# A change to a kernel

A Trainium2 kernel in raw Bass. Each change is traced through the code before it is run; then its result is given, and at the end why.

## The inputs

From the reference program:

~~~python
D_MODEL = 1024
BATCH = 1
SEQ = 256
DEPTH = 1
N_MEM = 256
EPS = 1e-6
NEG = -1e30
A_HEADS = 16
A_HEAD_DIM = 64
A_WIDTH = A_HEADS * A_HEAD_DIM
MOBA_BLOCK = 256
MOBA_TOPK = 3
MOBA_Q_CHUNK = 32
ROPE_THETA = 10000.0
B_HEADS = 8
B_KEY_DIM = 128
B_VAL_DIM = D_MODEL // B_HEADS
B_KEY_WIDTH = B_HEADS * B_KEY_DIM
B_VAL_WIDTH = B_HEADS * B_VAL_DIM
HGRN_CHUNK = 64
X_HEADS = 4
X_HEAD_DIM = D_MODEL // X_HEADS
FFN_HIDDEN = ((8 * D_MODEL + 3 * 256 - 1) // (3 * 256)) * 256
IN_WIDTHS = (A_WIDTH, A_WIDTH, A_WIDTH, B_KEY_WIDTH, B_KEY_WIDTH, B_VAL_WIDTH, B_VAL_WIDTH, D_MODEL, D_MODEL)
IN_WIDTH = A_WIDTH * 3 + B_KEY_WIDTH * 2 + B_VAL_WIDTH * 2 + D_MODEL * 2
DEPTH_2 = 2
CTX_LEN = 256
GRID_W = 64
N_MIXERS = 2
N_LAYERS_A = (DEPTH_2 + 1) // 2
N_LAYERS_B = DEPTH_2 // 2
BRANCH_WIDTH = D_MODEL
DA_HEAD_DIM = 64
DA_HEADS = BRANCH_WIDTH // (2 * DA_HEAD_DIM)
DA_QK_WIDTH = DA_HEADS * 2 * DA_HEAD_DIM
DA_IN_WIDTH = 2 * DA_QK_WIDTH + 2 * BRANCH_WIDTH
def setup_inputs(seed=0):
    out = dict(first_inputs(seed))
    for name, value in second_inputs(seed + 1).items():
        if name != "x":
            out[name + "_2"] = value
    return out
def setup_inputs(seed=0):
    import zlib
    import numpy as np
    out = dict(_drawn_inputs(seed))
    spreads = {}
    factors = {'norm_mix_g': 5.298,
     'hgrn_lb_logits': 2.695,
     'hgrn_norm_g': 7.691,
     'norm_x_g': 8.0,
     'norm_mem_g': 8.0,
     'norm_ffn_g': 3.948,
     'final_norm_g': 2.808,
     'ada_b_2': 2.678,
     'post_g_2': 2.721,
     'a_subln_g_2': 3.35,
     'b_qk_g_2': 8.0}
    for name, (base, spread) in spreads.items():
        noise = np.random.default_rng([zlib.crc32(name.encode()), seed]).standard_normal(out[name].shape)
        drawn = base * np.exp(spread * noise) if base else spread * noise
        out[name] = __import__('jax').numpy.asarray(drawn.astype(out[name].dtype))
    for name, factor in factors.items():
        out[name] = (out[name] * factor).astype(out[name].dtype)
    return out
~~~

## The kernel

This version passes the check below. Parts that the changes do not touch are left out, as marked.

~~~python
import math
from contextlib import ExitStack
import numpy as np
import concourse.bass as bass
from concourse import mybir
F32 = mybir.dt.float32
F32R = mybir.dt.float32r
I32 = mybir.dt.int32
U32 = mybir.dt.uint32
ALU = mybir.AluOpType
ACT = mybir.ActivationFunctionType
AX_X = mybir.AxisListType.X
P = 128
T = 256
D = 1024
DT = D // P
EPS = 1e-6
NEG = -1e30
FFN = 2816
FT = FFN // P
A_HEADS, A_HD = 16, 64
B_HEADS = 8
X_HEADS, X_HD = 4, 256
DA_HEADS, DA_HD = 8, 64
GQ_HEADS, GQ_KV, GQ_HD = 8, 2, 128
LAM_INIT = 0.8 - 0.6 * math.exp(-0.3 * 0)
ADA_TILES = 48
ADA_GROUPS = 3
LEVELS = 7
TWO_PI = 2 * math.pi
PI_A = 6.28125
PI_B = float(np.float32(int((TWO_PI - PI_A) * 2 ** 20) / 2 ** 20))
PI_C = TWO_PI - PI_A - PI_B
ROUND = 1.5 * 2 ** 23
PI_F = 3.1415925
COLS = {}
# ... lines 37 to 42 left out
NCOLS = _at
RAW, HL, LOOK = 7, 4, 3
NLIN = 3
def program(nc, dram, out_dram):
    ctx = ExitStack()
    with ctx:
        base = 16512
        SLAB = DT * T * 4
        at = [base]
        def place(name, shape, dt=F32, offset=None):
            n = int(np.prod(shape[1:])) * 4
            if offset is None:
                offset = at[0]
                at[0] += (n + 31) // 32 * 32
            return nc.alloc_sbuf_tensor_at(name, shape, dt, offset=offset)
# ... lines 58 to 60 left out
        slab0 = at[0]
        at[0] += 14 * SLAB
        def slab(name, i, shape, dt=F32, extra=0):
            return place(name, [P] + shape, dt, slab0 + i * SLAB + extra)
        probs = place("probs", [P, 4, 512])
        probsT = place("probsT", [P, 2, 512])
# ... lines 67 to 72 left out
        mhalf = place("mhalf", [P, 1])
        ident = place("ident", [P, P])
        ones = place("ones", [P, P])
        causal = place("causal", [P, 2 * P])
# ... lines 77 to 84 left out
        lamt = place("lamt", [P, 6])
        coef = place("coef", [P, 4, 8])
        assert at[0] <= 229368, at[0]
        xT = slab("xT", 0, [DT, T])
        XH, XL = slab("XH", 1, [DT, T], F32R), slab("XL", 2, [DT, T], F32R)
        Q, K = slab("Q", 3, [DT, T]), slab("K", 4, [DT, T])
        V = slab("V", 5, [2, D])
        qb, fb, og = slab("qb", 6, [DT, T]), slab("fb", 7, [DT, T]), slab("og", 9, [DT, T])
        ib = slab("ib", 8, [2, D])
        ga, gb = slab("ga", 10, [DT, T]), slab("gb", 11, [DT, T])
        AH, AL = slab("AH", 12, [DT, T], F32R), slab("AL", 13, [DT, T], F32R)
        memT = slab("memT", 0, [DT, T])
        MH, ML = slab("MH", 1, [DT, T], F32R), slab("ML", 2, [DT, T], F32R)
        kh = slab("kh", 3, [DT, T])
        decF, decB = slab("decF", 4, [4, T]), slab("decB", 4, [4, T], F32, SLAB // 2)
        qk = [slab("qk0", 5, [2, 4, T]), slab("qk1", 12, [2, 4, T])]
        KX, VX = slab("KX", 13, [DT, T]), slab("VX", 0, [2, D])
        HH, HLo = slab("HH", 7, [DT, T], F32R), slab("HLo", 8, [DT, T], F32R)
        GH, GL = slab("GH", 1, [DT, T], F32R), slab("GL", 2, [DT, T], F32R)
        hres = slab("hres", 3, [DT, T])
        NH, NL = slab("NH", 5, [DT, T], F32R), slab("NL", 6, [DT, T], F32R)
        QX = slab("QX", 7, [DT, T])
        CH, CL = slab("CH", 8, [DT, T], F32R), slab("CL", 9, [DT, T], F32R)
        FH, FL = slab("FH", 7, [FT, T], F32R), slab("FL", 10, [FT, T], F32R)
        X2, XC = slab("X2", 0, [DT, T]), slab("XC", 1, [DT, T])
        WH, WL = slab("WH", 12, [2, DT, T], F32R), slab("WL", 3, [2, DT, T], F32R)
        silu_c = slab("silu_c", 2, [DT, 32])
        adaT = slab("adaT", 0, [512])
        wideT = [slab("wideT0", 2, [4, 512]), slab("wideT1", 5, [4, 512])]
        Q2, K2 = slab("Q2", 10, [DT, 2 * T]), slab("K2", 8, [DT, 2 * T])
        V2 = slab("V2", 6, [4, D])
        ZH, ZL = slab("ZH", 8, [DT, 2 * T], F32R), slab("ZL", 6, [DT, 2 * T], F32R)
        Y2 = slab("Y2", 12, [DT, 2 * T])
        QB = slab("QB", 10, [DT, T])
        KB = slab("KB", 11, [GQ_KV, 2 * T])
        VB = slab("VB", 11, [4, GQ_KV * GQ_HD], F32, SLAB // 2)
        BH, BL = slab("BH", 8, [DT, T], F32R), slab("BL", 9, [DT, T], F32R)
        YB = slab("YB", 12, [DT, T])
        W3H, W3L = slab("W3H", 6, [2, DT, T], F32R), slab("W3L", 3, [2, DT, T], F32R)
        def psum(name):
            return ctx.enter_context(nc.psum_tensor(name, [P, 512], F32))
        lin = [psum(f"lin{i}") for i in range(NLIN)]
        sc_bank = [psum("score0"), psum("score1")]
        pt_bank, o_bank, sum_bank = psum("pt_bank"), psum("o_bank"), psum("sum_bank")
        da_banks = [sc_bank[0], sc_bank[1], lin[1], lin[2]]
        ada_bank = [sc_bank[0], sc_bank[1], pt_bank]
        hg_banks = [(sc_bank[0], sc_bank[1]), (pt_bank, o_bank)]
        def sem(name):
            return ctx.enter_context(nc.semaphore(name))
        w_landed = [sem(f"w_landed{i}") for i in range(RAW)]
        w_hi_ready, w_lo_ready = sem("w_hi_ready"), sem("w_lo_ready")
        w_used = sem("w_used")
        c_in, c_ready = sem("c_in"), sem("c_ready")
        ada_used, ada_out, ada_turned, ada_ready = (sem(n) for n in ("ada_used", "ada_out", "ada_turned", "ada_ready"))
        lin_out = [sem(f"lin_out{i}") for i in range(NLIN)]
        cols_in = sem("cols_in")
# ... lines 141 to 164 left out
        def col(name, i=0):
            return cols[:, COLS[name][0] + i:COLS[name][0] + i + 1]
        def colr(name):
            a, n = COLS[name]
            return cols[:, a:a + n]
# ... lines 170 to 179 left out
        def evac_pending():
            while pending:
                steps.append(("evac", pending.pop(0)))
        def lin_step(stage, t, kts, feat, op, width, evac, kind="split", part=None):
            pieces = []
            for tt in ([t] if feat else [t, t + 1]):
                k = 0
                while k < kts and part != 1:
                    n = min(DT, kts - k)
                    tile = {"stage": stage, "t": tt, "k": k, "n": n, "kind": kind, "i": len(tiles)}
                    tile["s"] = n_split[0]
                    n_split[0] += 1
                    tiles.append(tile)
                    pieces.append(tile)
                    k += n
            g = n_lin[0]
            n_lin[0] += 1
            stage_last[stage] = g
            slot = len(rot_uses)
            if evac[0] == "silu":
                rot_uses.append(("lin", g + 1))
                n_gate[0] += 1
            elif evac[0] == "zgate":
                n_z[0] += 1
                rot_uses.append(("z", n_z[0]))
            if part == 0:
                n_half[0] += 1
            pos = n_split[0]
            s = {"g": g, "pieces": pieces, "feat": feat, "op": op, "w": width, "evac": evac, "part": part,
                 "t": t, "stage": stage, "pos": pos, "kind": kind, "kts": kts, "half": n_half[0],
                 "slot": slot, "z": n_z[0], "gate": n_gate[0], "first_slot": None if feat or kind != "split" else (pos - 2) % HL}
            assert feat or (pos % 2 == 0)
            if evac[0] == "qk3":
                s["sq"] = new_sq(evac[3], 0, None, width // P, 1)
                lin_sq[0] = s["sq"]
            s["later"] = defer[0]
            steps.append(("lin", s))
            lin_of[stage, t] = g
            if defer[0]:
                pending.append(s)
        def operand(H, L, wide=False, ops=None):
            return {"H": H, "L": L, "wide": wide, "ops": ops}
        def new_norm(n_in, W):
            n = n_norm[0]
            n_norm[0] += 1
            return {"n": n, "inv": 1.0 / n_in, "w": W}
        def new_sq(N, k, src, tts, K):
            m = n_sq[0]
            n_sq[0] += 1
            N["m"] = n_sq[0]
            return {"N": N, "k": k, "src": src, "tts": tts, "K": K, "m": m}
        def sq_step(N, k, src, K=DT, after=None, kind="sq"):
            s = new_sq(N, k, src, N["w"] // P, K)
            s["after"] = after
            s["pos"] = n_split[0]
            if kind == "sq":
                steps.append(("sq", s))
                return
            if k:
                steps.append(("sqmm", N["late"]))
            N["late"] = s
            steps.append(("sqa", s))
        def rt_step(N):
            if "late" in N:
                steps.append(("sqmm", N["late"]))
            steps.append(("rt", {"N": N, "n": N["n"], "tts": N["w"] // P}))
        def bc_step(N):
            N["r"] = n_bc[0]
            n_bc[0] += 1
            steps.append(("bc", {"N": N, "n": N["n"], "r": N["r"], "tts": N["w"] // P, "w": N["w"]}))
        def bc_with(N):
            lin_s = steps[-1][1]
            bc_step(N)
            lin_s["bc"] = steps.pop()[1]
        def gain_step(k, src, gain, H, L, after=None):
            n_op[0] += 1
            n_hi[0] += 1
            steps.append(("gain", {"k": k, "src": src, "gain": gain, "H": H, "L": L, "after": after, "op": n_op[0],
                                   "hi": n_hi[0], "pos": n_split[0]}))
        def shift_step(N, layer, st, src, H, L):
            first = n_op[0]
            n_op[0] += DT
            n_hi[0] += DT
            steps.append(("shift", {"N": N, "layer": layer, "st": st, "src": src, "H": H, "L": L, "op0": first,
                                    "hi0": n_hi[0] - DT, "u0": n_u[0], "pos": n_split[0]}))
            n_u[0] += DT
        def post_step(N, layer, st, y, res, k):
            n_res[0] += 1
            steps.append(("post", {"N": N, "layer": layer, "st": st, "y": y, "res": res, "k": k, "res_n": n_res[0]}))
            return n_res[0]
# ... lines 270 to 275 left out
        def rope_step(dst, halves, cos, sin, after_g=None, after_res=None):
            steps.append(("rope", {"r": n_rope[0], "dst": dst, "half": halves, "cos": cos, "sin": sin,
                                   "after_g": after_g, "after_res": after_res, "slot": len(rot_uses)}))
            n_rope[0] += 1
            rot_uses.append(("rope", n_rope[0]))
        ada_at = [0]
        def ada_some(k):
            for _ in range(k):
                g, kt = divmod(ada_at[0], DT)
                if g == ADA_GROUPS:
                    return
                ada_at[0] += 1
                pair = []
                for half in range(2):
                    n = 2 * DT * g + 2 * kt + half
                    tile = {"stage": "ada", "t": n, "k": 0, "n": DT, "kind": "ada", "i": len(tiles), "a": n}
                    tiles.append(tile)
                    pair.append(tile)
                steps.append(("adamm", {"g": g, "k": kt, "pair": pair, "stream": pair[1]["i"] + 1}))
                if kt == DT - 1:
                    steps.append(("adaout", {"g": g}))
        def ada_turn(g):
            steps.append(("adaturn", {"g": g}))
        def attention(new_units, fill):
# ... lines 300 to 338 left out
        NX = new_norm(D, T)
# ... lines 340 to 345 left out
        XW = operand(XH, XL, ops=ops)
        def feat8(stage, op, evac, width=T, kts=DT, fill=None):
            for t in range(8):
                lin_step(stage, t, kts, True, op, width, evac)
                if fill:
                    fill(t)
# ... lines 352 to 390 left out
        def fill_w():
            for _ in range(3):
                if todo:
                    n, t, ev, feat = todo.pop(0)
                    lin_step(n, t, DT, feat, XW, T, ev)
                    if n == "og_b" and t == 7:
                        steps.append(("gates", {"g": n_lin[0] - 1, "sig": [fb], "silu": [qb, og]}))
        attention([head_a(h) for h in range(A_HEADS)], fill_w)
# ... lines 399 to 403 left out
        NM = new_norm(D, T)
# ... lines 405 to 414 left out
        MW = operand(MH, ML, ops=ops)
        kv = [("k_x", t, ("R", KX, NM), True) for t in range(8)] + [("v_x", t, ("tok", VX, t, NM), False) for t in range(0, 8, 2)]
        ROUNDS = LEVELS + 2
        def hform(i):
            steps.append(("hform", {"grp": i // ROUNDS, "r": i % ROUNDS, "i": i}))
        def hg_norm(pr):
            N = new_norm(P, 512)
            sq_step(N, 0, qb[:, 2 * pr:2 * pr + 2, :], 1, ("hg", 2 * (pr // 2) + 2))
            hg_norms.append(N)
            rt_step(N)
# ... lines 425 to 427 left out
        for i in range(2 * ROUNDS):
# ... lines 429 to 432 left out
            if kv:
                n, t, ev, feat = kv.pop(0)
                lin_step(n, t, DT, feat, MW, T, ev)
                if n == "k_x" and t == 0:
                    bc_with(NM)
            if i % ROUNDS == ROUNDS - 1:
# ... lines 439 to 456 left out
        def residual(stage, op, kts, gain, H, L, beside=None, ada_each=0):
            N = new_norm(D, T)
            ops = []
            for t in range(8):
                ada_some(ada_each)
                lin_step(stage, t, kts, True, op, T, ("add", hres))
                if t == 0 and beside:
                    beside()
                sq_step(N, t, hres[:, t, :], DT, ("g", lin_of[stage, t]), "late")
                if gain:
                    gain_step(t, hres[:, t, :], gain, H[:, t, :], L[:, t, :], ("g", n_lin[0] - 1))
                    ops.append(n_op[0])
            rt_step(N)
            return N, operand(H, L, ops=ops) if gain else None
# ... lines 471 to 473 left out
        def q_x():
            lin_step("q_x", q_todo.pop(0), DT, True, op3, T, ("R", QX, N3))
        q_x()
        bc_with(N3)
        for _ in range(3):
            q_x()
        def head_x(h):
            u = {"segs": [(0, 256, None), (256, 256, None)], "scale": X_HD ** -0.5, "rt": None, "need_q": 2 * h + 1,
                 "mm": [(s * 256, 256, QX[:, 2 * h + k, s * 128:s * 128 + 128], KX[:, 2 * h + k, :], k == 0, k == 1)
                        for s in range(2) for k in range(2)]}
            pv = []
            for dv in range(2):
                for kt in range(2):
                    pv.append((dv * 256, 256, VX[:, kt, h * 256 + dv * 128:h * 256 + dv * 128 + 128],
                               (kt * 256, 256), kt == 0, kt == 1))
            return {"units": [u], "blocks": [(0, 0), (128, 256), (256, 128), (384, 384)], "out": (0, 128), "pv": pv,
                    "copies": [(slice(0, 512), probsT, slice(0, 512))], "first": True, "last": True,
                    "evac": ("split", [(CH[:, 2 * h + dv, :], CL[:, 2 * h + dv, :], slice(dv * 256, dv * 256 + 256))
                                       for dv in range(2)])}
        def fill_x():
            if q_todo:
                q_x()
                q_x()
        attention([head_x(h) for h in range(X_HEADS)], fill_x)
        N4, op4 = residual("wo_x", operand(CH, CL), DT, "norm_ffn", NH, NL)
        steps.append(("silu_c", {}))
        NP = [new_norm(D, T), new_norm(D, T)]
        for t in range(FT):
            if 2 <= t < 2 + 2 * DT:
                ada_some(1)
            if t == 2 + DT + 1:
                ada_turn(0)
            elif t == 2 + 2 * DT + 1:
                ada_turn(1)
            lin_step("gate", t, DT, True, op4, T, ("silu", None, N4))
            if t == 0:
                bc_with(N4)
            lin_step("up", t, DT, True, op4, T, ("up", None, N4))
            if 4 <= t < 4 + DT:
                sq_step(NP[1], t - 4, XC[:, t - 4, :], DT, "ctx", "late")
            elif t == 4 + DT:
                rt_step(NP[1])
        ops_c = []
        def ctx_norm():
            bc_step(NP[1])
            shift_step(NP[1], 0, 1, XC, WH, WL)
            ops_c.extend(n_op[0] - DT + k + 1 for k in range(DT))
        N5, _ = residual("ffn_out", operand(FH, FL), FT, None, None, None, ctx_norm, ada_each=1)
        ada_turn(2)
        bc_step(N5)
        for k in range(DT):
            n_res[0] += 1
            steps.append(("final", {"N": N5, "k": k, "res_n": n_res[0]}))
            sq_step(NP[0], k, X2[:, k, :], DT, ("res", n_res[0]))
        rt_step(NP[0])
        bc_step(NP[0])
        shift_step(NP[0], 0, 0, X2, WH, WL)
        ops2 = [n_op[0] - DT + k + 1 for k in range(DT)]
        W2 = operand(WH, WL, True, ops2)
        for t in range(8):
            lin_step("q_2", t, DT, True, W2, 2 * T, ("act", Q2))
            if t:
                rope_step(Q2[:, t - 1, 0:T], 32, tab2[:, 0, :], tab2[:, 1, :], n_lin[0] - 2)
        for t in range(8):
            lin_step("k_2", t, DT, True, W2, 2 * T, ("act", K2))
            rope_step(K2[:, t - 1, 0:T] if t else Q2[:, 7, 0:T], 32, tab2[:, 0, :], tab2[:, 1, :], n_lin[0] - 2)
        for t in range(0, 8, 2):
            for part in range(2):
                lin_step("v_2", t, DT, False, W2, 2 * T, ("tok", V2, t, None), "split", part)
            if t == 0:
                rope_step(K2[:, 7, 0:T], 32, tab2[:, 0, :], tab2[:, 1, :], n_lin[0] - 3)
        roped_2 = n_rope[0]
        assert ada_at[0] == DT * ADA_GROUPS
        combo_da, unit_da = len(combos), len(units)
        def head_da(h):
            made = []
            vh = [V2[:, i, h * 128:h * 128 + 128] for i in range(4)]
            for part in range(3):
                us = []
                for s in range(2):
                    qq = Q2[64 * s:64 * s + 64, h, :]
                    kk_ = K2[64 * s:64 * s + 64, h, :]
                    if part < 2:
                        segs = [(0, 512, None)]
                        mm = [(0, 512, qq[:, part * 128:part * 128 + 128], kk_, True, True)]
                    else:
                        segs = [(0, 256, None), (256, 256, None)]
                        mm = [(i * 256, 256, qq[:, 256 + i * 128:384 + i * 128], kk_[:, 256:512], True, True)
                              for i in range(2)]
# ... lines 563 to 575 left out
                made.append({"units": us, "blocks": blocks, "out": (0, 128), "pv": pv, "copies": copies, "head": h,
                             "first": True, "last": True, "evac": ("copy", Q2[:, h, :], 512)})
            return made
        heads_before = len(groups)
        sub = []
        fills = [0]
        def sub_norm(h):
            N = new_norm(P, 512)
            sub.append(N)
            sq_step(N, 0, Q2[:, h, :], 1, ("heads", heads_before + h + 1), "late")
        def sub_apply(h):
            bc_step(sub[h])
            n_res[0] += 1
            steps.append(("headn", {"N": sub[h], "dst": Q2[:, h, :], "gain": ("subln", 0), "res_n": n_res[0],
                                    "heads": heads_before + h + 1}))
        def fill_da():
            h, part = divmod(fills[0], 3)
            fills[0] += 1
            if part == 0 and h >= 2:
                sub_apply(h - 2)
            elif part == 1 and h >= 1:
                sub_norm(h - 1)
            elif part == 2 and h >= 1:
                rt_step(sub[h - 1])
        attention([c for h in range(DA_HEADS) for c in head_da(h)], fill_da)
# ... lines 601 to 607 left out
        NY = new_norm(D, 2 * T)
# ... lines 609 to 612 left out
        NQ = [new_norm(D, T), new_norm(D, T)]
        ops3 = []
        def add_y(st, ks):
            res = XC if st else X2
            for k in ks:
                r = post_step(NY, 0, st, Y2[:, k, st * T:(st + 1) * T], res, k)
                sq_step(NQ[st], k, res[:, k, :], DT, ("res", r))
            if ks[-1] == DT - 1:
                rt_step(NQ[st])
        def norm_q(st):
            bc_step(NQ[st])
            shift_step(NQ[st], 1, st, XC if st else X2, W3H, W3L)
            ops3.append([n_op[0] - DT + k + 1 for k in range(DT)])
# ... lines 626 to 632 left out
        def finish(late):
            if late is None:
                return
            steps.append(("sqmm", late["sq"]))
            rt_step(late["N"])
            if late["t"] is not None:
                rope_step(QB[:, late["t"], :], 64, tab2[:, 2, :], tab2[:, 3, :], late["g"])
        def q_tile(t):
            lin_step("q_3", t, DT, True, W3x, T, ("qk3", QB, ("qk_g", 0), q_norms[t]))
            finish(late)
            return {"sq": lin_sq[0], "N": q_norms[t], "g": n_lin[0] - 1, "t": t}
# ... lines 644 to 685 left out
        NZ = new_norm(D, T)
# ... lines 687 to 712 left out
        def after_lin(eng, g):
            for b in range(NLIN):
                uses = len(range(b, g + 1, NLIN))
                if uses:
                    eng.wait_ge(lin_out[b], uses)
        def lin_done(eng, s):
            if s["part"] == 0:
                eng.wait_ge(half_done, s["half"])
            else:
                eng.wait_ge(w_used, s["pos"])
# ... lines 723 to 737 left out
        def half_views(i):
            grp, r = divmod(i, ROUNDS)
            half = 1 << (r - 1)
            cutv = lambda a: a.rearrange("p h (b c) -> p (h b) c", c=2 * half)
            hs = slice(4 * grp, 4 * grp + 4)
            return half, cutv(decF[:, :, :]), cutv(decB[:, :, :]), cutv(qb[:, hs, :]), cutv(kh[:, hs, :]), \
                cutv(qk[i % 2][:, 0, :, :]), cutv(qk[i % 2][:, 1, :, :])
        def key_rounds(i):
            return sum(1 for j in range(i) if j % ROUNDS >= 2)
        def landed(eng, tile):
            eng.wait_ge(w_landed[tile["i"] % RAW], 16 * (tile["i"] // RAW + 1))
        def rot_free(eng, slot):
            if slot >= 2:
                kind, n = rot_uses[slot - 2]
                if kind == "rope":
                    eng.wait_ge(roped, n)
                elif kind == "z":
                    eng.wait_ge(gate_used, n)
                else:
                    eng.wait_ge(lin_out[n % NLIN], n // NLIN + 1)
        block = ctx.enter_context(nc.Block())
        @block.sync
        def _(sp):
# ... lines 761 to 765 left out
            def load(tile):
                i = tile["i"]
                if i >= RAW:
                    old = tiles[i - RAW]
                    if old["kind"] == "split":
                        sp.wait_ge(w_hi_ready, old["s"] + 1)
                        sp.wait_ge(w_lo_ready, old["s"] + 1)
                    else:
                        sp.wait_ge(ada_used, old["a"] + 1)
                n = tile["n"] * P
                sp.dma_start(raw[:, i % RAW, 0:n], dram[tile["stage"]][tile["t"], :, tile["k"] * P:tile["k"] * P + n])\
                    .then_inc(w_landed[i % RAW], 16)
# ... lines 778 to 781 left out
            sp.wait_ge(stored, 16)
        @block.tensor
        def _(pe):
            seen_op = []
            def setup(s):
                pe.wait_ge(tables, 2)
                pe.wait_ge(ms_ready, 1)
                nc.tensor.matmul(sum_bank[:, 0:2], ones[0:64, :], lamt[0:64, 0:2], start=True, stop=True)\
                    .then_inc(tables_pe, 1)
            def linear(s):
                products(s)
                if "bc" in s:
                    bc(s["bc"])
            def products(s):
# ... lines 796 to 810 left out
                H, L, wide = op["H"], op["L"], op["wide"]
                new = op["ops"] is not None and op not in seen_op
                if new:
                    seen_op.append(op)
                two_streams = len(H.shape) == 4
                def moving(X, k):
                    return (X[:, :, k, :] if wide else X[:, 0, k, :]) if two_streams else X[:, k, :]
                def tokens(X, k, tt):
                    if two_streams:
                        return X[:, tt // 2, k, tt % 2 * P:(tt % 2 + 1) * P]
                    return X[:, k, tt * P:(tt + 1) * P]
                for tile in s["pieces"]:
# ... lines 823 to 827 left out
                    for k in range(tile["n"]):
# ... lines 829 to 832 left out
                        if new:
                            pe.wait_ge(op_ready, op["ops"][kk])
                        nc.tensor.matmul(bank[:, 0:W], wh, moving(H, kk), start=first, stop=False)
                        nc.tensor.matmul(bank[:, 0:W], wh, moving(L, kk), start=False, stop=False)
                        last = nc.tensor.matmul(bank[:, 0:W], wl, moving(H, kk), start=False, stop=final)
                    last.then_inc(w_used, 1)
                if s["feat"]:
                    return
                slot = s["first_slot"]
                tts = range(2) if s["part"] is None else range(2 * s["part"], 2 * s["part"] + 2)
                for tt in tts:
                    o = bank[:, tt % 2 * 2 * P:(tt % 2 + 1) * 2 * P]
                    for k in range(DT):
                        wh = w_hi[:, slot:slot + 2, k * P:(k + 1) * P]
                        wl = w_lo[:, slot:slot + 2, k * P:(k + 1) * P]
                        xh, xl = tokens(H, k, tt), tokens(L, k, tt)
                        nc.tensor.matmul(o, xh, wh, start=(k == 0), stop=False)
                        nc.tensor.matmul(o, xh, wl, start=False, stop=False)
                        last = nc.tensor.matmul(o, xl, wh, start=False, stop=(k == DT - 1))
                if s["part"] == 0:
                    last.then_inc(half_done, 1)
                else:
                    last.then_inc(w_used, 2)
            def adamm(s):
                if s["g"] == 0 and s["k"] == 0:
                    pe.wait_ge(c_ready, 1)
                    pe.wait_ge(exped, unit_da)
                for half, tile in enumerate(s["pair"]):
                    landed(pe, tile)
                for half, tile in enumerate(s["pair"]):
                    for b in range(2):
                        r0 = 32 * (2 * half + b)
                        last = nc.tensor.matmul(ada_bank[s["g"]][r0:r0 + 32, :], silu_c[:, s["k"], :],
                                                raw[:, tile["i"] % RAW, b * 512:(b + 1) * 512],
                                                start=s["k"] == 0, stop=s["k"] == DT - 1)
                    last.then_inc(ada_used, 1)
            def adaturn(s):
                pe.wait_ge(ada_out, s["g"] + 1)
                if s["g"]:
                    pe.wait_ge(ada_ready, s["g"])
                for i in range(4):
                    last = nc.tensor.transpose(o_bank[:, i * P:(i + 1) * P], adaT[:, i * P:(i + 1) * P], ident[:, :])
                last.then_inc(ada_turned, 1)
            def sq(s):
                pe.wait_ge(sq_ready, s["m"] + 1)
                if s["k"] == 0:
                    pe.wait_ge(const_in, 80)
                    if s["n_rt"]:
                        pe.wait_ge(ms_ready, s["n_rt"])
                    if s["n_bc"]:
                        pe.wait_ge(rstd_ready, s["n_bc"])
                for tt in range(s["tts"]):
                    last = nc.tensor.matmul(sum_bank[:, 2 * tt:2 * tt + 2], sqr[:, s["m"] % 2, tt * P:(tt + 1) * P],
                                            ones[:, 0:2], start=(s["k"] == 0 and tt == 0),
                                            stop=(s["k"] == s["K"] - 1 and tt == s["tts"] - 1))
                last.then_inc(sq_used, 1)
            def bc(s):
                pe.wait_ge(diag_ready, s["r"] + 1)
                pe.wait_ge(ms_ready, s["n_rt"])
                if s["r"] == 0:
                    pe.wait_ge(tables_act, 2)
                if s["n_bc"]:
                    pe.wait_ge(rstd_ready, s["n_bc"])
                nc.tensor.matmul(sum_bank[:, 0:s["w"]], ones[:, :], diag[:, 0:s["tts"], :], start=True, stop=True)\
                    .then_inc(bc_ready, 1)
            def score(u):
                i = u["u"]
                if i >= 2:
                    pe.wait_ge(exped, i - 1 if i < unit_da + 4 else i + 1 - u["ring"])
# ... lines 902 to 908 left out
                for c0, w, q_, k_, st, sp_ in u["mm"]:
                    last = nc.tensor.matmul(u["bank"][:, c0:c0 + w], q_, k_, start=st, stop=sp_)
                last.then_inc(scored, 1)
            def transp(cb):
                c = cb["c"]
                pe.wait_ge(probs_ready, c + 1)
                if c:
                    pe.wait_ge(pt_ready, c)
                src = probs[:, cb["units"][-1]["u"] % 4, :]
                for c0, d0 in cb["blocks"]:
                    last = nc.tensor.transpose(pt_bank[:, d0:d0 + P], src[:, c0:c0 + P], ident[:, :])
                last.then_inc(transposed, 1)
            def values(cb):
                pe.wait_ge(pt_ready, cb["c"] + 1)
                if cb["first"] and cb["g0"]:
                    pe.wait_ge(heads_out, cb["g0"])
                r0, m = cb["out"]
                for c0, w, v_, b, st, sp_ in cb["pv"]:
                    moving = probsT[:, cb["c"] % 2, b[0]:b[0] + b[1]] if isinstance(b, tuple) else b
                    last = nc.tensor.matmul(o_bank[r0:r0 + m, c0:c0 + w], v_, moving, start=st, stop=sp_)
                last.then_inc(pv_done, 1)
            def hform(s):
                i, r = s["i"], s["r"]
# ... lines 932 to 936 left out
                else:
                    pe.wait_ge(heads_out, att_a_groups)
                if s["grp"] == 1 and r == 1:
                    pe.wait_ge(hg_out, 2)
                banks = hg_banks[i % 2]
                for h in range(4):
# ... lines 943 to 947 left out
                    if r <= LEVELS:
                        for tt in range(2):
                            last = nc.tensor.matmul(b[:, o + tt * P:o + (tt + 1) * P], kv_[:, tt * P:(tt + 1) * P],
                                                    qv[:, tt * P:(tt + 1) * P], start=True, stop=True)
                    else:
                        last = nc.tensor.matmul(b[:, o:o + P], kv_[:, 0:P], qv[:, P:2 * P], start=True, stop=True)
                last.then_inc(hg_scored, 1)
            def hvalues(s):
                grp = s["grp"]
                after_lin(pe, stage_last["g_b"])
                pe.wait_ge(hg_taken, (grp + 1) * (LEVELS + 2))
                for h in range(4):
# ... lines 960 to 962 left out
                    v_ = [ib[:, i, hh * P:(hh + 1) * P] for i in range(2)]
                    nc.tensor.matmul(b[:, o:o + P], v_[0], probs[:, h // 2, o:o + P], start=True, stop=True)
                    nc.tensor.matmul(b[:, o + P:o + 2 * P], v_[0], probs[:, 2, h * P:(h + 1) * P], start=True, stop=False)
                    last = nc.tensor.matmul(b[:, o + P:o + 2 * P], v_[1], probs[:, h // 2, o + P:o + 2 * P],
                                            start=False, stop=True)
                    if h % 2:
                        last.then_inc(hg_pv, 1)
            do = {"setup": setup, "lin": linear, "sq": sq, "sqmm": sq, "bc": bc, "score_mm": score, "transp": transp,
                  "values": values, "hform": hform, "hvalues": hvalues, "adamm": adamm, "adaturn": adaturn}
# ... lines 972 to 975 left out
        def _(pool):
            nc.gpsimd.memset(mhalf[:, :], -0.5).then_inc(pool_const, 1)
            pool.wait_ge(pool_const, 1)
            for kind, s in steps:
# ... lines 980 to 992 left out
                if kind == "load_ctx":
                    pool.wait_ge(w_used, w_out_pos)
                    pool.dma_start(silu_c[:, :, :], dram["c_cols"]).then_inc(c_in, 16)
                    pool.dma_start(XC[:, :, :], dram["ctxT"]).then_inc(ctx_in, 16)
                if kind == "hform" and s["r"] >= 2:
                    i, r = s["i"], s["r"]
                    pool.wait_ge(hg_dec, s["grp"] * LEVELS + r - 1)
# ... lines 1000 to 1004 left out
        def _(act):
            chained = [0]
            split_done = [0]
            scal = nc.scalar
            def chain(ins):
                chained[0] += 1
                ins.then_inc(act_chain, 1)
                act.wait_ge(act_chain, chained[0])
            def split(upto, stream):
                for i in range(split_done[0], min(upto, len(splits))):
                    tile = splits[i]
                    if tile["i"] >= stream + RAW - 3:
                        return
                    landed(act, tile)
                    if i >= HL:
                        act.wait_ge(w_used, i - HL + 1)
                    n = tile["n"] * P
                    scal.copy(w_hi[:, i % HL, 0:n], raw[:, tile["i"] % RAW, 0:n]).then_inc(w_hi_ready, 1)
                    split_done[0] = i + 1
            def setup(s):
                act.wait_ge(tables, 1)
                scal.activation(cs1[:, :, :], cs1[:, :, :], ACT.Sin).then_inc(tables_act, 1)
                act.wait_ge(tables_pe, 1)
                scal.activation(lamt[:, 2:4], sum_bank[:, 0:2], ACT.Exp).then_inc(tables_act, 1)
                act.wait_ge(tables, 4)
                scal.activation(lbt[:, 1:3, :], lbt[:, 1:3, :], ACT.Exp).then_inc(tables_act, 1)
            def silu_c_(s):
                act.wait_ge(c_in, 16)
                scal.activation(silu_c[:, :, :], silu_c[:, :, :], ACT.Silu).then_inc(c_ready, 1)
            def adaout(s):
                act.wait_ge(ada_used, 2 * DT * (s["g"] + 1))
                if s["g"]:
                    act.wait_ge(ada_turned, s["g"])
                scal.copy(adaT[:, :], ada_bank[s["g"]][:, :]).then_inc(ada_out, 1)
            def square(s, src, W):
                m = s["m"]
                if m >= 2:
                    act.wait_ge(sq_used, m - 1)
                dst = sqr[:, m % 2, 0:W]
                if len(src.shape) == 3:
                    dst = dst.rearrange("p (h t) -> p h t", h=src.shape[1])
                scal.activation(dst, src, ACT.Square).then_inc(sq_ready, 1)
            def sq(s):
                source_ready(act, s["after"], s["k"] == 0)
                square(s, s["src"], s["N"]["w"])
            def linear(s):
                g, ev, t, W = s["g"], s["evac"], s["t"], s["w"]
                bank = lin[g % NLIN]
                free = lin_out[g % NLIN]
                if ev[0] == "act":
                    lin_done(act, s)
                    scal.copy(ev[1][:, t, 0:W], bank[:, 0:W]).then_inc(free, 1)
                elif ev[0] == "tok":
                    lin_done(act, s)
                    cs = slice(t * P, (t + 2) * P)
                    if ev[3] is None:
                        a = 0 if s["part"] is None else 2 * s["part"]
                        scal.copy(ev[1][:, a:a + 2, cs], bank[:, :].rearrange("p (t n) -> p t n", t=2)).then_inc(free, 1)
                    else:
                        n = ev[3]["n"]
                        act.wait_ge(rt_ready, ev[3]["rti"] + 1)
                        for tt in range(2):
                            ins = scal.activation(ev[1][:, tt, cs], bank[:, tt * 2 * P:(tt + 1) * 2 * P], ACT.Copy,
                                                  scale=rt[:, n, tt:tt + 1])
                        ins.then_inc(free, 1)
                elif ev[0] == "silu":
                    after_lin(act, g)
                    r = rot[:, s["slot"] % 2, 0:W]
                    scal.activation(r, r, ACT.Silu).then_inc(silu_done, 1)
                elif ev[0] == "zgate":
                    lin_done(act, s)
                    rot_free(act, s["slot"])
                    scal.activation(rot[:, s["slot"] % 2, 0:W], bank[:, 0:W], ACT.Silu).then_inc(free, 1)
                elif ev[0] == "qk3":
                    lin_done(act, s)
                    square(s["sq"], bank[:, 0:W], W)
                    scal.activation(ev[1][:, t, 0:W], bank[:, 0:W], ACT.Copy, scale=col(*ev[2])).then_inc(free, 1)
            def gates_(s):
                after_lin(act, s["g"])
                for a in s["silu"]:
                    scal.activation(a[:, :, :], a[:, :, :], ACT.Silu).then_inc(gates_ready, 1)
                for a in s["sig"]:
                    scal.activation(a[:, :, :], a[:, :, :], ACT.Sigmoid).then_inc(gates_ready, 1)
            def gain(s):
                act.wait_ge(cols_in, 16)
                source_ready(act, "mem" if s["gain"] == "norm_mem" else s["after"], s["k"] == 0)
                if s["pos"]:
                    act.wait_ge(w_used, s["pos"])
                scal.activation(s["H"], s["src"], ACT.Copy, scale=col(s["gain"], s["k"])).then_inc(op_hi, 1)
            def shift(s):
                if s["pos"]:
                    act.wait_ge(w_used, s["pos"])
                for k in range(DT):
                    act.wait_ge(u_ready, s["u0"] + k + 1)
                    scal.activation(s["H"][:, s["st"], k, :], probs[:, k % 2, 0:T], ACT.Identity,
                                    bias=ada[:, 24 * s["layer"] + k, s["st"]:s["st"] + 1]).then_inc(op_hi, 1)
            def rope(s):
                if s["after_g"] is not None:
                    after_lin(act, s["after_g"])
                if s["after_res"]:
                    act.wait_ge(res_ready, s["after_res"])
                r, hf = s["slot"], s["half"]
                rot_free(act, r)
                for p0 in range(0, P, 2 * hf):
                    scal.mul(rot[p0:p0 + hf, r % 2, 0:T], s["dst"][p0 + hf:p0 + 2 * hf, :], -1.0)
                    ins = scal.copy(rot[p0 + hf:p0 + 2 * hf, r % 2, 0:T], s["dst"][p0:p0 + hf, :])
                ins.then_inc(rot_ready, 1)
            def score(u):
                i = u["u"]
                act.wait_ge(maxed, i + 1)
                if i >= 4:
                    act.wait_ge(transposed, units[i - 4]["c"] + 1)
                for j, (c0, w, mask) in enumerate(u["segs"]):
                    dst = probs[:, i % 4, c0:c0 + w]
                    ins = scal.activation(dst, dst if mask is not None else u["bank"][:, c0:c0 + w], ACT.Exp,
                                          bias=stat[:, 0, i % 4, j:j + 1],
                                          scale=u["scale"] if u["rt"] is None else stat[:, 3, i % 4, 0:1],
                                          accum_out=stat[:, 1, i % 4, j:j + 1])
                ins.then_inc(exped, 1)
            def transp(cb):
                act.wait_ge(transposed, cb["c"] + 1)
                if cb["pvo"] >= 2:
                    act.wait_ge(pv_done, cb["pvo"] - 1)
                for src, dst, cs in cb["copies"]:
                    src = pt_bank[:, src]
                    if cs is not None:
                        dst = dst[:, cb["c"] % 2, cs]
                    else:
                        src = src.rearrange("p (a n) -> p a n", a=dst.shape[1])
                    scal.copy(dst, src).then_inc(pt_ready, 1)
            def hvalues(s):
                for j in range(2):
                    act.wait_ge(hg_pv, 2 * s["grp"] + j + 1)
                    a = 4 * s["grp"] + 2 * j
                    scal.copy(qb[:, a:a + 2, :], sc_bank[j][:, :].rearrange("p (h t) -> p h t", h=2))\
                        .then_inc(hg_out, 1)
            do = {"setup": setup, "lin": linear, "sq": sq, "sqa": sq, "gain": gain, "shift": shift, "score_exp": score,
# ... lines 1142 to 1157 left out
        def _(dve):
# ... lines 1159 to 1161 left out
            def chain(ins):
                chained[0] += 1
                ins.then_inc(dve_chain, 1)
                dve.wait_ge(dve_chain, chained[0])
# ... lines 1166 to 1209 left out
            def two_parts(H, L, src):
                chain(vec.tensor_copy(H, src))
                return vec.tensor_sub(L, src, H.bitcast(F32))
            def r_of(N, w):
                dve.wait_ge(rstd_ready, N["r"] + 1)
                return rstd[:, N["r"] % 2, 0:w]
            def linear(s):
                if not s["later"]:
                    evacuate(s)
            def evacuate(s):
# ... lines 1220 to 1238 left out
                elif ev[0] == "zgate":
                    O_, H, L = ev[1:]
# ... lines 1241 to 1254 left out
            def rt_(s):
                w = s["tts"]
                dve.wait_ge(sq_used, s["N"]["m"])
                sums = sum_bank[:, 0:2 * w].rearrange("p (t two) -> p t two", two=2)[:, :, 0]
                vec.tensor_scalar(ms[:, s["n"], 0:w], sums, s["N"]["inv"], EPS, ALU.mult, ALU.add).then_inc(ms_ready, 1)
            def bc(s):
                N, w = s["N"], s["tts"]
                dve.wait_ge(rt_ready, N["rti"] + 1)
                if s["r"]:
                    dve.wait_ge(bc_ready, s["r"])
                dve.wait_ge(const_in, 80)
                r = rt[:, N["n"], 0:w].unsqueeze(2).broadcast_to([P, w, P])
                i_ = ident[:, :].unsqueeze(1).broadcast_to([P, w, P])
                vec.tensor_tensor(diag[:, 0:w, :], i_, r, ALU.mult).then_inc(diag_ready, 1)
                dve.wait_ge(bc_ready, s["r"] + 1)
                vec.tensor_copy(rstd[:, s["r"] % 2, 0:s["w"]], sum_bank[:, 0:s["w"]]).then_inc(rstd_ready, 1)
            def cosr(s):
                dve.wait_ge(tables_act, 1)
                r = rstd[:, 0, 0:T]
                dve.wait_ge(rstd_ready, 1)
                vec.tensor_mul(cs1[:, 0, :], cs1[:, 0, :], r)
                chain(vec.tensor_mul(cs1[:, 1, :], cs1[:, 1, :], r))
            def gain(s):
                dve.wait_ge(op_hi, s["hi"])
                vec.scalar_tensor_tensor(s["L"], s["src"], col(s["gain"], s["k"]), s["H"].bitcast(F32), ALU.mult,
                                         ALU.subtract).then_inc(op_ready, 1)
# ... lines 1281 to 1303 left out
            def adaput(s):
                g = s["g"]
                dve.wait_ge(ada_turned, g + 1)
                got = o_bank[:, :].rearrange("p (i j x) -> p j i x", i=4, j=4)[:, :, :, 0:2]
                b_ = colr("ada_b")[:, 16 * g:16 * g + 16].rearrange("p (j i) -> p j i", j=4).unsqueeze(3)\
                    .broadcast_to([P, 4, 4, 2])
                vec.tensor_tensor(ada[:, 16 * g:16 * g + 16, :].rearrange("p (j i) s -> p j i s", j=4), got, b_, ALU.add)\
                    .then_inc(ada_ready, 1)
# ... lines 1312 to 1325 left out
            def final(s):
                k = s["k"]
                if k == 0:
                    after_lin(dve, stage_last["ffn_out"])
                vec.scalar_tensor_tensor(X2[:, k, :], hres[:, k, :], col("final", k), r_of(s["N"], T), ALU.mult,
                                         ALU.mult).then_inc(res_ready, 1)
            def headn(s):
                w = s["N"]["w"]
                r = r_of(s["N"], w)
                if s["gain"] is None:
                    after_lin(dve, stage_last["k_3"])
                    vec.tensor_mul(s["dst"], s["dst"], r).then_inc(res_ready, 1)
                else:
                    dve.wait_ge(heads_out, s["heads"])
                    vec.scalar_tensor_tensor(s["dst"], s["dst"], lamt[:, 5:6], r, ALU.mult, ALU.mult)\
                        .then_inc(res_ready, 1)
                dve.wait_ge(res_ready, s["res_n"])
            def hgate(s):
                pr = s["pr"]
                r = r_of(s["N"], 512)
                dve.wait_ge(hg_out, 4)
                for j in range(2):
                    h = 2 * pr + j
                    ins = vec.scalar_tensor_tensor(qb[:, h, :], qb[:, h, :], col("hgrn", h), r[:, j * T:(j + 1) * T],
                                                   ALU.mult, ALU.mult)
                chain(ins)
                two = slice(2 * pr, 2 * pr + 2)
                chain(vec.tensor_mul(qb[:, two, :], qb[:, two, :], og[:, two, :]))
                two_parts(HH[:, two, :], HLo[:, two, :], qb[:, two, :]).then_inc(op_ready, 1)
            def rope(s):
                r = rot[:, s["slot"] % 2, 0:T]
                dve.wait_ge(rot_ready, s["r"] + 1)
                if s["r"] >= roped_a:
                    dve.wait_ge(tab_in, 16)
                vec.tensor_mul(s["dst"], s["dst"], s["cos"])
                chain(vec.tensor_mul(r, r, s["sin"]))
                vec.tensor_add(s["dst"], s["dst"], r).then_inc(roped, 1)
# ... lines 1363 to 1405 left out
            def values(cb):
# ... lines 1407 to 1417 left out
                else:
                    vec.tensor_copy(ev[1], o_bank[:, 0:ev[2]]).then_inc(heads_out, 1)
            def hprep(s):
                dve.wait_ge(gates_ready, 3)
                for h in range(B_HEADS):
                    ins = vec.tensor_scalar(fb[:, h, :], fb[:, h, :], lbt[:, 3, h:h + 1], lbt[:, 0, h:h + 1],
                                            ALU.mult, ALU.add)
                chain(ins)
                chain(vec.tensor_scalar(kh[:, :, :], fb[:, :, :], -1.0, 1.0, ALU.mult, ALU.add))
# ... lines 1427 to 1496 left out
def tiled(w):
    k, n = w.shape
    return np.ascontiguousarray(w.reshape(k // P, P, n // P, P).transpose(2, 1, 0, 3).reshape(n // P, P, k))
def feature_major(x):
    return np.ascontiguousarray(x.T.reshape(DT, P, -1).transpose(1, 0, 2))
# ... lines 1502 to 1522 left out
def kernel(**inputs):
# ... lines 1524 to 1528 left out
    def put(name, rows):
        at, n = COLS[name]
        vec[:rows.shape[1], at:at + n] = rows.T
# ... lines 1532 to 1546 left out
    def cut(w, names, widths):
        at = 0
        for n, c in zip(names, widths):
            stages[n] = w[:, at:at + c]
            at += c
# ... lines 1552 to 1565 left out
    dram = {n: nc.dram_tensor(f"in_{n}", v.shape, mybir.dt.from_np(v.dtype), kind="ExternalInput").ap()
            for n, v in arrays.items()}
    out = nc.dram_tensor("out", (P, DT, T), F32, kind="ExternalOutput").ap()
# ... lines 1569 to 1573 left out
~~~

## The check

Each version is built for the chip and then run in the instruction-level simulator with its race detector on. The run must end, and the outputs must be finite and agree with the reference within bounds. A version can fail by a data race, a semaphore race, a deadlock, NaN or inf, wrong values, a read of memory that it has not written, or a refusal by the build. The simulator fills memory that was never written with NaN and refuses most reads of bytes that still belong to an earlier tile.

## Change 1, to the kernel above

~~~diff
--- before.py
+++ after.py
@@ -109,7 +109,7 @@
         X2, XC = slab("X2", 0, [DT, T]), slab("XC", 1, [DT, T])
         WH, WL = slab("WH", 12, [2, DT, T], F32R), slab("WL", 3, [2, DT, T], F32R)
         silu_c = slab("silu_c", 2, [DT, 32])
-        adaT = slab("adaT", 0, [512])
+        adaT = slab("adaT", 2, [2, 512], F32, SLAB // 2)
         wideT = [slab("wideT0", 2, [4, 512]), slab("wideT1", 5, [4, 512])]
         Q2, K2 = slab("Q2", 10, [DT, 2 * T]), slab("K2", 8, [DT, 2 * T])
         V2 = slab("V2", 6, [4, D])
@@ -499,12 +499,10 @@
         steps.append(("silu_c", {}))
         NP = [new_norm(D, T), new_norm(D, T)]
         for t in range(FT):
-            if 2 <= t < 2 + 2 * DT:
+            if 2 <= t < 2 + 2 * DT and t % 2 == 0:
                 ada_some(1)
-            if t == 2 + DT + 1:
+            elif t == 2 + 2 * DT + 1:
                 ada_turn(0)
-            elif t == 2 + 2 * DT + 1:
-                ada_turn(1)
             lin_step("gate", t, DT, True, op4, T, ("silu", None, N4))
             if t == 0:
                 bc_with(N4)
@@ -519,11 +517,11 @@
             shift_step(NP[1], 0, 1, XC, WH, WL)
             ops_c.extend(n_op[0] - DT + k + 1 for k in range(DT))
         N5, _ = residual("ffn_out", operand(FH, FL), FT, None, None, None, ctx_norm, ada_each=1)
-        ada_turn(2)
         bc_step(N5)
         for k in range(DT):
             n_res[0] += 1
             steps.append(("final", {"N": N5, "k": k, "res_n": n_res[0]}))
+            ada_some(1)
             sq_step(NP[0], k, X2[:, k, :], DT, ("res", n_res[0]))
         rt_step(NP[0])
         bc_step(NP[0])
@@ -532,6 +530,8 @@
         W2 = operand(WH, WL, True, ops2)
         for t in range(8):
             lin_step("q_2", t, DT, True, W2, 2 * T, ("act", Q2))
+            if t in (2, 4):
+                ada_turn(t // 2)
             if t:
                 rope_step(Q2[:, t - 1, 0:T], 32, tab2[:, 0, :], tab2[:, 1, :], n_lin[0] - 2)
         for t in range(8):
@@ -871,7 +871,7 @@
                 if s["g"]:
                     pe.wait_ge(ada_ready, s["g"])
                 for i in range(4):
-                    last = nc.tensor.transpose(o_bank[:, i * P:(i + 1) * P], adaT[:, i * P:(i + 1) * P], ident[:, :])
+                    last = nc.tensor.transpose(o_bank[:, i * P:(i + 1) * P], adaT[:, s["g"] % 2, i * P:(i + 1) * P], ident[:, :])
                 last.then_inc(ada_turned, 1)
             def sq(s):
                 pe.wait_ge(sq_ready, s["m"] + 1)
@@ -1033,9 +1033,9 @@
                 scal.activation(silu_c[:, :, :], silu_c[:, :, :], ACT.Silu).then_inc(c_ready, 1)
             def adaout(s):
                 act.wait_ge(ada_used, 2 * DT * (s["g"] + 1))
-                if s["g"]:
-                    act.wait_ge(ada_turned, s["g"])
-                scal.copy(adaT[:, :], ada_bank[s["g"]][:, :]).then_inc(ada_out, 1)
+                if s["g"] >= 2:
+                    act.wait_ge(ada_turned, s["g"] - 1)
+                scal.copy(adaT[:, s["g"] % 2, :], ada_bank[s["g"]][:, :]).then_inc(ada_out, 1)
             def square(s, src, W):
                 m = s["m"]
                 if m >= 2:
~~~

### Trace

1. Hunks in order.
   - H1: `adaT` moves from slab 0, `[512]`, to slab 2 at byte offset SLAB/2, `[2, 512]`.
   - H2: in the gate loop, `ada_some(1)` runs only on even t, and only `ada_turn(0)` remains, at t = 19.
   - H3: `ada_turn(2)` after `ffn_out` goes; `ada_some(1)` enters each `final` iteration.
   - H4: `ada_turn(1)` and `ada_turn(2)` enter the `q_2` loop after tiles 2 and 4.
   - H5: the PE transpose reads `adaT[:, g % 2]`.
   - H6: ACT's `adaout` writes `adaT[:, g % 2]` and waits `ada_turned` >= g - 1, only for g >= 2.

2. H1, bytes. SLAB = 8·256·4 = 8192. The new tile is 2·512·4 = 4096 bytes at 4096..8191 of slab 2, ending exactly at the slab end. `silu_c` is 8·32·4 = 1024 bytes at 0..1023. These are disjoint, and no space is added because the slabs are fixed.

3. H1, owners over time. Slab 2 also holds `XL`, `ML`, `GL` and `wideT0`. `XC` fills slab 1 exactly, and `WL` covers slabs 3 and 4. `GL`'s last named use is the operand before the X attention. Does ACT's first `adaT` write come after PE's reads of it? `adaout(0)` waits `ada_used` >= 16, raised by adamm matmuls that PE issues after those products. The Trainium skill states that MATMULs start and complete in program order, so the `GL` reads are done. The load of `silu_c` into the same slab also waits `w_used, w_out_pos`.

4. H1, the later owner. `wideT0` takes all of slab 2 for the DA heads. Its users lie in left-out head_da lines, but the printed ACT `transp` copies wait `transposed`, raised by PE after both adaturns of the `q_2` loop. The last reads of `adaT` and of `silu_c` are earlier on PE, so they are complete. In exchange slab 0 is freed of `adaT`, which matters because `final` now writes `X2` there while group 2 is still being formed.

5. H2 and H3, the count. Gate loop: `2 <= t < 18 and t % 2 == 0` gives t = 2, 4, ..., 16, eight calls, group 0 complete with `adaout(0)` at t = 16. At t = 19 the `if` is false and the `elif` fires `ada_turn(0)`. FT = 22, so 19 is reached. `residual` with `ada_each=1` gives eight, group 1, with `adaout(1)` before `ffn_out` tile 7. `final` gives eight, group 2, with `adaout(2)` at k = 7. The total is 24, so `assert ada_at[0] == DT * ADA_GROUPS` holds.

6. H6, the semaphore values and slots.
   - g = 0 writes slot 0 after `ada_used` 16.
   - g = 1 writes slot 1 after 32, the first use of that slot.
   - g = 2 writes slot 0 after 48 and `ada_turned` >= 1, which is the reader of slot 0 finishing.
   
   On PE, adaturn(g) waits `ada_out` >= g + 1, so it reads slot 0, 1, 0 after the right copy. A slot swap would need adaout(2) to pass adaturn(0); the wait on 1 forbids that.

7. Can the waits circle? adaturn(0) sits at t = 19, ahead of adaout(2) in every queue. adaturn(1) sits after `q_2` tile 2 and waits `ada_out` 2, raised back in `ffn_out`. adaturn(2) waits `ada_out` 3 (from `final`) and `ada_ready` 2, from DVE's `adaput(1)`, which waits `ada_turned` 2. On DVE, adaput(1) precedes the rope of tile 1, and it needs PE through `q_2` tile 2. That product needs a free lin bank, given by ACT, whose earlier steps need only DVE work queued before adaput(1). Tile 4 likewise: the bank of tile 1 is freed by ACT's copy, which precedes ACT's rope for that tile. No circle in the printed lines.

8. Raw ring with 16 ada tiles in a row. Tile i reuses the slot of i - 7. The ada loads of `final` wait on splits of `ffn_out` tiles or on `ada_used` of earlier ada tiles, both consumed earlier. Could ACT's look-ahead block on a `q_2` tile that cannot land? `if tile["i"] >= stream + RAW - 3: return` admits only tiles below stream + 4. After `ffn_out` tile 7 the first `q_2` tile is stream + 16, so ACT returns. At a later adamm, the admitted tile needs at most tile stream - 4 consumed, which belongs to the preceding adamm. The dispatch that passes `stream` is left out; the arithmetic gives no stall.

9. PSUM banks. Group 0 uses score0, group 1 score1, group 2 `pt_bank`. Between the X attention and the DA attention no printed step uses these except ada. Each matmul group occupies its own 32-partition quadrant with `start=s["k"] == 0`; the Trainium skill says the first-matmul clear covers the bank on the quadrants written, so the four groups do not disturb one another. Squares and broadcasts go to `sum_bank`. DA's later writes to the three banks follow adaturn's waits on `ada_out` in PE order.

10. `o_bank`. Is DVE's `adaput(2)` read finished before DA `values` overwrites the bank? `values` waits `heads_out` and `pt_ready`, not `ada_ready`. Yet `pt_ready` follows `transposed`, which follows `probs_ready`; in the left-out lines that looks like a DVE result, and the printed ropes after tile 4 follow adaput(2) on the strict-FIFO VectorE, each ending in a chained wait and a `roped` increment. The order holds if score waits `roped` or `probs_ready` is DVE's; the score body is left out in part. Between turns, `pe.wait_ge(ada_ready, s["g"])` guards the bank directly.

11. Who reads `ada`, and is it there in time? Each group yields 16 columns. Layer 0 shift reads `24*0 + k`, 0..7, and its scale presumably 8..15, all group 0, turned at t = 19 before `ctx_norm`. Columns 16..23 and 24..31 are group 1, 32..47 group 2; layer 0's post and layer 1's shift come after the DA attention, past both turns. The one open point: DVE's `shift` is left out. A wait there on `ada_ready` >= 2 for layer 0 would now block DVE before adaput(1). No printed line shows such a count, and the data need only 1.

12. Step-list side effects. `bc_with` pops after the gate `lin_step` directly, untouched. In `final`, adamm between `final` and `sq` shifts no `pos`, since ada tiles do not raise `n_split`. adamm on PE needs no result of `final`, so squares still wait only `sq_ready`. The `rope_step` argument `n_lin[0] - 2` is unaffected by adaturn.

13. Weighing. The slots, counts, banks and the slab handover all close. The riskiest new access is adaout(2)'s write of slot 0, closed by `act.wait_ge(ada_turned, s["g"] - 1)`. The remaining doubt is the unseen `ada_ready` count in DVE's shift, which would mean a hang. The forecast is a pass.

Verdict before the run: it passes the check (chance of passing: 82 in 100).

### Result

The version passed the check. It also gave the right result on a Trainium2 chip.

## Why change 1 passed

A near version deadlocked:

~~~text
DeadlockException: Deadlock detected!
simulate(): machine quiescent with 27 timeline(s) still parked — deadlock:
  core 0 I-10554: parked on SemWait { wait: SyncWait { sync_type: semaphore, id: 132, ant_name: Some("ms_ready"), wait_mode: sem_ge_imm, wait_value: Some(11), wait_reg: None }, receive_overhead_ns: 35 }
  core 0 I-12048: parked on SemWait { wait: SyncWait { sync_type: semaphore, id: 114, ant_name: Some("ada_turned"), wait_mode: sem_ge_imm, wait_value: Some(2), wait_reg: None }, receive_overhead_ns: 8 }
[cut]
~~~

From that version to this one:

~~~diff
--- before.py
+++ after.py
@@ -110,5 +110,5 @@
         WH, WL = slab("WH", 12, [2, DT, T], F32R), slab("WL", 3, [2, DT, T], F32R)
         silu_c = slab("silu_c", 2, [DT, 32])
-        adaT = slab("adaT", 2, [512], F32, SLAB // 2)
+        adaT = slab("adaT", 2, [2, 512], F32, SLAB // 2)
         wideT = [slab("wideT0", 2, [4, 512]), slab("wideT1", 5, [4, 512])]
         Q2, K2 = slab("Q2", 10, [DT, 2 * T]), slab("K2", 8, [DT, 2 * T])
@@ -872,5 +872,5 @@
                     pe.wait_ge(ada_ready, s["g"])
                 for i in range(4):
-                    last = nc.tensor.transpose(o_bank[:, i * P:(i + 1) * P], adaT[:, i * P:(i + 1) * P], ident[:, :])
+                    last = nc.tensor.transpose(o_bank[:, i * P:(i + 1) * P], adaT[:, s["g"] % 2, i * P:(i + 1) * P], ident[:, :])
                 last.then_inc(ada_turned, 1)
             def sq(s):
@@ -1034,7 +1034,7 @@
             def adaout(s):
                 act.wait_ge(ada_used, 2 * DT * (s["g"] + 1))
-                if s["g"]:
-                    act.wait_ge(ada_turned, s["g"])
-                scal.copy(adaT[:, :], ada_bank[s["g"]][:, :]).then_inc(ada_out, 1)
+                if s["g"] >= 2:
+                    act.wait_ge(ada_turned, s["g"] - 1)
+                scal.copy(adaT[:, s["g"] % 2, :], ada_bank[s["g"]][:, :]).then_inc(ada_out, 1)
             def square(s, src, W):
                 m = s["m"]
~~~

The tight place is `adaout(2)` on ACT. The new `ada_some(1)` puts it in the last `final` iteration, ahead of that iteration's square, while `ada_turn(1)` is queued only after `q_2` tile 2. With one `adaT` slot, group 2's copy must wait until group 1 is transposed: `act.wait_ge(ada_turned, s["g"])` asks for 2. PE raises 2 only after `q_2` products. Those need W2, which `shift_step` makes after `rt_step(NP[0])`, which needs the square ACT has not issued.

The near version's message fits: one wait on `ada_turned` for 2, one on `ms_ready` for 11. The 2 is likely ACT's. DVE's `adaput(1)` also waits for 2, but it lies behind `rt_`, which waits `sq_used`. The 11 is likely NP[0]'s `ms_ready`; some calls behind that count are left out.

Two slots relax the wait to `act.wait_ge(ada_turned, s["g"] - 1)`, that is 1, raised by `adaturn(0)` at t = 19, earlier in every queue. Slot 0 is then free, and `adaturn(1)` still finds group 1 in slot 1. The rule, that an in-order queue must not wait on work depending on its own later instruction, comes from the code and the message.

The trace in hindsight. The forecast was right. Steps 6 and 7 decided it: `adaout(2)` waits for 1, and `adaturn(0)` is "ahead of adaout(2) in every queue".

Step 10 is false in "each ending in a chained wait": `rope` chains its middle `tensor_mul`; it ends in `tensor_add` with `.then_inc(roped, 1)`. Step 12 is false in "squares still wait only `sq_ready`": at k = 0 PE also waits `const_in` and, when counted, `ms_ready` and `rstd_ready`. Step 7 is false in "given by ACT": with NLIN = 3, `q_2` tile 2 takes the bank of `ffn_out` tile 7, whose evacuation `("add", hres)` has no branch in ACT's printed `linear`. The conclusion stands, since `final` at k = 0 makes DVE wait for that evacuation (`after_lin(dve, stage_last["ffn_out"])`) well before adaput(1).

Steps 3, 4, 8, 10 and 11 rested partly on left-out lines or guesses. The pass settles step 11's doubt for the simulator, as the chip run does for the chip: no hang from an `ada_ready` count in `shift`.

To carry over. When the consumer of a shared staging buffer is moved later than the next write to it, check that the buffer-free wait names a read queued before that write, and that the slots are enough for it.
